# A change to a kernel

A Trainium2 kernel in raw Bass. Each change is traced through the code before it is run; then its result is given, and at the end why.

## The inputs

From the reference program:

~~~python
D_MODEL = 1024
BATCH = 1
SEQ = 256
DEPTH = 2
HEAD_DIM = 64
MLA_HEADS = D_MODEL // 2 // HEAD_DIM
MLA_NOPE = 64
MLA_ROPE = 32
MLA_QK = MLA_NOPE + MLA_ROPE
MLA_V = HEAD_DIM
Q_LORA = 3 * D_MODEL // 8
KV_LORA = D_MODEL // 4
ROPE_THETA = 10000.0
Q_BLOCK = 128
DIL_HEADS = D_MODEL // 2 // HEAD_DIM
DIL_HD = HEAD_DIM
DIL_PATTERNS = ((128, 1), (512, 4), (2048, 16))
DIL_Q_BLOCK = 64
N_BUCKETS = 32
MAX_DIST = 1024
MIX_WIDTH = MLA_HEADS * MLA_V + DIL_HEADS * DIL_HD
IN_SPLITS = (Q_LORA, KV_LORA, MLA_ROPE, DIL_HEADS * DIL_HD, DIL_HEADS * DIL_HD, DIL_HEADS * DIL_HD)
IN_WIDTH = sum(IN_SPLITS)
D_FF = 2816
CONV_W = 3
EPS = 1e-6
GRID_W = 64
CTX_LEN = 256
ATTN_W = D_MODEL // 2
N_Q_HEADS = ATTN_W // HEAD_DIM
N_KV_HEADS = max(1, N_Q_HEADS // 4)
GQA_GROUP = N_Q_HEADS // N_KV_HEADS
KV_W = N_KV_HEADS * HEAD_DIM
ROPE_AXIS_DIM = HEAD_DIM // 2
FOURIER_W = D_MODEL // 4
FOURIER_GROUPS = 4
FOURIER_GROUP_DIM = FOURIER_W // FOURIER_GROUPS
HYENA_BANDS = 16
def setup_inputs(seed=0):
    out = dict(first_inputs(seed))
    for name, value in second_inputs(seed + 1).items():
        if name != "x":
            out[name + "_2"] = value
    return out
def setup_inputs(seed=0):
    import zlib
    import numpy as np
    out = dict(_drawn_inputs(seed))
    spreads = {}
    factors = {'attn_norm': 7.655,
     'g_cq': 8.0,
     'g_ckv': 8.0,
     'g_mla_q': 8.0,
     'g_mla_k': 8.0,
     'g_dil_q': 8.0,
     'g_dil_k': 8.0,
     'conv_b': 5.238,
     'g_pre_mix_2': 3.54,
     'g_post_mix_2': 16.594,
     'g_post_ffn_2': 20.339,
     'g_q_2': 8.0,
     'g_k_2': 8.0,
     'b_hy_conv_2': 30.431,
     'hy_b1_2': 6.263,
     'hy_fr1_2': 8.0,
     'hy_b2_2': 4.174,
     'hy_fr2_2': 8.0,
     'b_ffn_conv_2': 7.129,
     'g_pre_ffn_2': 3.62}
    for name, (base, spread) in spreads.items():
        noise = np.random.default_rng([zlib.crc32(name.encode()), seed]).standard_normal(out[name].shape)
        drawn = base * np.exp(spread * noise) if base else spread * noise
        out[name] = jnp.asarray(drawn.astype(out[name].dtype))
    for name, factor in factors.items():
        out[name] = (out[name] * factor).astype(out[name].dtype)
    return out
~~~

## The kernel

This version passes the check below. Parts that the changes do not touch are left out, as marked.

~~~python
from contextlib import ExitStack
import numpy as np
import concourse.bass as bass
from concourse import mybir
F32 = mybir.dt.float32
I32 = mybir.dt.int32
FR = mybir.dt.float32r
ALU = mybir.AluOpType
ACT = mybir.ActivationFunctionType
AX_X = mybir.AxisListType.X
P = 128
SEQ, D, L = 256, 1024, 2
KD = D // P
NT = SEQ // P
# ... lines 15 to 31 left out
PIECES = 3
# ... lines 33 to 46 left out
def constants():
# ... lines 48 to 83 left out
    row, col = np.repeat(np.arange(4), 64), np.tile(np.arange(64), 4)
# ... lines 85 to 89 left out
def build(nc, A, out, known):
# ... lines 91 to 95 left out
    with ctx:
        ring = sb("ring", [P, SLOTS, CH])
        xs = sb("xs", [P, 4, D])
        hH = sb("hH", [P, KD, 512], FR)
        hL = sb("hL", [P, KD, 512], FR)
# ... lines 101 to 107 left out
        ss = sb("ss", [P, 16])
        rr = sb("rr", [P, 16])
# ... lines 110 to 116 left out
        root = sb("root", [P, 16])
# ... lines 118 to 143 left out
        xn = view(scr, D, 2, D)
# ... lines 145 to 175 left out
        PSV = ctx.enter_context(nc.psum_tensor("psv", [P, 4, 512], F32))
# ... lines 177 to 179 left out
        feat_high = sem("feat_high")
        feat_split = sem("feat_split")
# ... lines 182 to 185 left out
        V_free = sem("V_free")
# ... lines 187 to 212 left out
        root_ready = sem("root_ready")
# ... lines 214 to 218 left out
        rows_normalised = sem("rows_normalised")
# ... lines 220 to 242 left out
        FULL = {"V": V_full, "S": S_full}
        FREE = {"V": V_free, "S": S_free}
# ... lines 245 to 248 left out
        def mark(cat, *key, by=1):
            count[cat] = count.get(cat, 0) + by
            marks[(cat,) + key] = count[cat]
            if cat in ("V_free", "S_free"):
                marks[(cat,) + key] = marks[("n", cat[0]) + key] + 1
            return by
        def at(cat, *key):
            return known.get((cat,) + key, 1)
        def bank(kind, *key):
            n = known.get(("n", kind) + key, 0)
            return (PSV if kind == "V" else PSS)[:, n % 4, :]
        tab_dram = nc.dram_tensor("bias_scratch", [HEADS, 512], F32, kind="Internal").ap()
# ... lines 261 to 266 left out
            return S2[:, 2048 + (i % 4) * 512:2560 + (i % 4) * 512]
        def cbuf(i):
            return S2[:, (i % 8) * 512:(i % 8) * 512 + 512]
        def col(name, k, rows=P):
            c = COL[name] + k
            return colp[0:rows, c:c + 1]
        def kt_cols(w, c0, n):
            return w[:, c0:c0 + n].rearrange("(k p) n -> p k n", p=P)
        chunks = []
        freed = []
        pieces = []
        first_piece = {}
        raws = [0]
        section = [0]
        def add_raw(w, c0, n):
            kin = w.shape[0] // P
            h = (kin + 1) // 2
            v = kt_cols(w, c0, n)
            chunks.append((kin, n, [((slice(0, h), slice(0, n)), v[:, 0:h, :]),
                                    ((slice(h, kin), slice(0, n)), v[:, h:kin, :])]))
# ... lines 287 to 326 left out
        MOD1 = [{"start": [], "pairs": {0: 0, 2: 1, 4: 2, 6: 3}, "ffn": [4]},
# ... lines 328 to 451 left out
        def _(pe):
# ... lines 453 to 456 left out
            def open_(kind, *key):
# ... lines 458 to 460 left out
                if n >= 4:
                    pe.wait_ge(FREE[kind], n - 3)
# ... lines 463 to 484 left out
            def keep_clock(kind, n, width=256):
                b = (PSV if kind == "V" else PSS)[:, nth[kind] % 4, :]
                if n and nth[kind] >= 4:
                    pe.wait_ge(FREE[kind], nth[kind] - 3)
                for _ in range(n):
                    settle(mm(b[:, 0:width], ident[:, :], colp[:, 0:width] if width > P else ident[:, :]))
            def accum(o, pairs, kind=None, key=()):
                n = len(pairs)
                for k, (a, b) in enumerate(pairs):
                    ins = mm(o, a, b, start=(k == 0), stop=(k == n - 1))
                    if k == n - 1 and kind:
                        ins.then_inc(FULL[kind], mark(kind + "_full", *key))
                    else:
                        settle(ins)
            def transposes(kind, key, pairs, rows=P):
                b = open_(kind, *key)
                for k, (src, cols) in enumerate(pairs):
                    ins = pe.transpose(b[0:src.shape[-1], cols], src, ident[0:rows, 0:rows])
                    if k < len(pairs) - 1:
                        settle(ins)
                ins.then_inc(FULL[kind], mark(kind + "_full", *key))
            def to_features(ph, tiles, l=0, cs=(), spare=()):
                tiles = list(tiles)
                steps = len(cs) + 1 if cs else 0
                for i in range(max(len(tiles), steps)):
                    if i < steps:
                        modulation_step(l, cs, i)
                    if i >= len(tiles):
                        continue
                    t = tiles[i]
# ... lines 515 to 523 stand in the diff
            def project(src, w, n, tiles, key, c0=0, kinds="VS"):
                for t in tiles:
                    kind = kinds[t % 2]
                    b = open_(kind, *key, t)
                    accum(b[:, 0:n], [(src[:, k, t * P:(t + 1) * P], w[:, k, c0:c0 + n]) for k in range(w.shape[1])],
                          kind, key + (t,))
            def piece_order(banks, n, tail):
                m = n - PIECES if tail else n
# ... lines 532 to 535 left out
                    owed.append(piece_used)
                ws = []
                for b in banks:
                    for q in range(m, n):
                        if len(ws) < n - m:
# ... lines 541 to 560 stand in the diff
            def attention(ph, units, l=0, mods={}, heads=None):
                n = len(units) // 2
                for p in range(n + 2):
                    if heads and p in (2, 3):
                        heads(p - 2)
# ... lines 566 to 568 left out
                    if p < n:
                        two = (2 * p, 2 * p + 1)
                        kind = "V" if units[2 * p]["bias"] is not None else "S"
                        b = [open_(kind, ph, "score", i) for i in two]
                        segs = len(units[2 * p]["scores"])
                        order = [(m, k) for k in range(segs) for m in (0, 1)] if units[2 * p]["half"] else [(m, k) for m in (0, 1) for k in range(segs)]
                        for m, k in order:
                            q, ky, c = units[two[m]]["scores"][k]
                            ins = mm(b[m][:, c], q, ky)
                            if k == segs - 1:
                                ins.then_inc(FULL[kind], mark(kind + "_full", ph, "score", two[m]))
# ... lines 580 to 601 left out
            def modulation_step(l, cs, i):
                if i == 0:
                    pe.wait_ge(cond_silu, at("cond_silu", "all"))
                    pe.wait_ge(cond_pads, at("cond_pads", "fold"))
                if i < len(cs):
                    modulation_row(l, cs[i])
                if i:
                    modulation_col(l, cs[i - 1])
# ... lines 610 to 649 left out
                        accum(b[:, HYW:512], [(dftF[:, t, SEQ + f * P:SEQ + (f + 1) * P], hdif[:, t, :]) for t in range(NT)],
                              "V", (ph, "KF", f))
            def ffn(ph, ntok, tiles, act):
                for j in range(NJ):
# ... lines 654 to 660 stand in the diff
                        pe.wait_ge(act_split, at("act_split", ph, j))
                    c, n = slice(t * P, (t + 1) * P), slice(h * 512, (h + 1) * 512)
                    ins = mm3(b[:, :], (hH[:, j % KD, c], hL[:, j % KD, c]), (w[0][:, 0, n], w[1][:, 0, n]), j == 0, j == NJ - 1)
                    if j == NJ - 1:
                        ins.then_inc(FULL[kind], mark(kind + "_full", ph, "down", t, h))
            pe.wait_ge(ident_in, at("ident_in", "all"))
            keep_clock("V", 20, P)
            pe.wait_ge(rows_in, at("rows_in", "all"))
            for g in range(0, NGRP, 4):
                transposes("V", ("cols", g), [(stage[:, g + k, :], slice(k * P, k * P + P)) for k in range(min(4, NGRP - g))])
            for l in range(L):
                ph = ("b1", l)
                to_features(ph + ("mix",), range(NT), 0, MOD1[l]["start"])
                if l == 0:
                    pe.wait_ge(table_in, at("table_in", "all"))
                    pe.wait_ge(ones_written, at("ones_written", "all"))
# ... lines 677 to 685 stand in the diff
                        transposes("VS"[t], (ph, "lat", base, t),
                                   [(lat[:, t, off + k * P:off + (k + 1) * P], slice(k * P, k * P + P)) for k in range(kin)])
                project_split(range(NT), [512] * NT, (ph, "in", 3))
                for base, kin, n in ((0, 3, 384), (3, 2, 512)):
                    pe.wait_ge(V_free, at("V_free", ph, "lat", base, 0))
                    pe.wait_ge(S_free, at("S_free", ph, "lat", base, 1))
                    for c in range(2):
                        if base == 0 or c == 0:
                            w = chunk()
                        project(latT[:, base:base + kin, :], w, n, range(NT), (ph, "lift", base, c), c0=n * c if base else 0, kinds="SS")
# ... lines 696 to 699 left out
                if l == 0:
                    pe.wait_ge(table_spread, at("table_spread", "all"))
                    for h in range(HEADS):
                        src = bands[0][:, h, :] if h < 5 else bands[5][:, h - 5, :]
                        ins = mm(open_("VS"[h % 2], "band", h)[:, 0:TOEP], flip, src)
                        ins.then_inc(FULL["VS"[h % 2]], mark("VS"[h % 2] + "_full", "band", h))
                project_split(range(NT), [512] * NT, (ph, "in", 4))
                pe.wait_ge(dil_heads, at("dil_heads", ph))
                for t in range(NT):
                    for g in range(2):
                        transposes("VS"[g], (ph, "dT", t, g),
                                   [(dqk[:, t, 8 * g + 2 * k:8 * g + 2 * k + 2, :].rearrange("p a b -> p (a b)"),
                                     slice(k * P, k * P + P)) for k in range(4)])
                def mla_transposes(t):
                    pe.wait_ge(mla_heads, at("mla_heads", ph))
                    for g in range(4):
                        transposes("VS"[g % 2], (ph, "qkT", t, g), [(qk[:, t, 4 * g + k, :], slice(k * P, k * P + P)) for k in range(4)])
                pe.wait_ge(V_free, at("V_free", ph, "dT", 1, 0))
                pe.wait_ge(S_free, at("S_free", ph, "dT", 1, 1))
                attention(ph, units1, 0, MOD1[l]["pairs"], mla_transposes)
                pe.wait_ge(V_free, at("V_free", ph, "pv", 15))
# ... lines 721 to 727 stand in the diff
                last = l == L - 1
                nt = 2 if last else 4
                ntok = nt * P
                def gate_rows(which):
                    for v in range(nt // 2):
                        keep_clock("V", 2 if v else 5)
# ... lines 734 to 747 left out
                for s in range(nt // 2):
                    for t in range(NT):
                        pe.wait_ge(FREE["VS"[t]], at("VS"[t] + "_free", ph, "kvf", 2 * s + t))
# ... lines 751 to 821 left out
        def _(sp):
            sp.dma_start(xs[:, 0, :], A["x"][0, 0:P, :]).then_inc(x_in, mark("x_in", "all", by=16))
            sp.dma_start(xs[:, 1, :], A["x"][0, P:SEQ, :]).then_inc(x_in, mark("x_in", "all", by=16))
            sp.dma_start(ident[:, :], A["k_ident"]).then_inc(ident_in, mark("ident_in", "all", by=16))
            parameter_rows(sp, 0)
            for i, (kin, n, parts) in enumerate(chunks):
# ... lines 828 to 834 left out
                for (ks, cs, *rows), src in parts:
                    sp.dma_start(v[rows[0] if rows else slice(0, P), ks, cs], src).then_inc(loaded[i % SLOTS], 16)
        def ffn_products(gp, ph, ntok, act):
            def product(j):
# ... lines 839 to 841 left out
                if j == 0 and ph[0] == "b2":
                    gp.wait_ge(V_free, at("V_free", ph, "gate", 1, ntok // SEQ - 1, 1))
                gp.wait_ge(V_free, at("V_free", ph, "up", j, 1))
                gp.tensor_tensor(act[:, j, 0:ntok], cbuf(2 * j)[:, 0:ntok], cbuf(2 * j + 1)[:, 0:ntok], ALU.mult).then_inc(ffn_act, mark("ffn_act", ph, j))
            def split(j):
                gp.wait_ge(ffn_act, at("ffn_act", ph, j))
                if j == 0:
                    gp.wait_ge(V_full, at("V_full", ph, "up", NJ - 1, 1))
                if j >= KD:
                    gp.wait_ge(piece_used, first_piece[ph, "down"] + j - KD + 1)
# ... lines 852 to 854 left out
                gp.tensor_tensor(lo, a, hi.bitcast(F32), ALU.subtract).then_inc(act_split, mark("act_split", ph, j))
# ... lines 856 to 862 left out
        def _(gp):
# ... lines 864 to 880 left out
            for l in range(L):
                if l:
                    gp.wait_ge(mla_heads, at("mla_heads", ("b1", l - 1)))
# ... lines 884 to 896 left out
                if l == L - 1:
                    gp.wait_ge(V_free, at("V_free", ("b1", l), "out", 1, 1))
# ... lines 899 to 912 left out
            gp.wait_ge(residual_updated, at("residual_updated", ("b2", L - 1), "ffn", 1))
# ... lines 914 to 917 left out
        def _(v):
# ... lines 919 to 924 left out
            def told(cat, *key):
                by = mark(cat, *key)
                newest[0], newest[1] = SEM[cat], marks[(cat,) + key]
                return by
            def wrap(x, k, r):
                v.tensor_scalar(k, x, INV2PI, MAGIC, ALU.mult, ALU.add).then_inc(vector_step, step())
                v.wait_ge(vector_step, steps[0])
                v.tensor_scalar(k, k, MAGIC, None, ALU.subtract).then_inc(vector_step, step())
# ... lines 933 to 939 left out
            def inverse(dst, x, roots):
                t = nwt[:, 0:size(dst)]
                if len(dst.shape) == 3:
                    t = t.rearrange("p (t h) -> p t h", h=dst.shape[2])
                v.reciprocal(dst, roots).then_inc(vector_step, step())
                v.wait_ge(vector_step, steps[0])
                v.tensor_tensor(t, dst, dst, ALU.mult).then_inc(vector_step, step())
                v.wait_ge(vector_step, steps[0])
                v.scalar_tensor_tensor(t, t, -0.5, x, ALU.mult, ALU.mult).then_inc(vector_step, step())
                v.wait_ge(vector_step, steps[0])
                v.scalar_tensor_tensor(dst, t, 1.5, dst, ALU.add, ALU.mult).then_inc(vector_step, step())
                v.wait_ge(vector_step, steps[0])
            split_n = [0]
            def splits_to(q, ahead=PIECES - 1):
                q = same_section(q, min(q + ahead, len(pieces) - 1))
                while split_n[0] <= q:
                    p = split_n[0]
                    split_n[0] += 1
                    raw, hi, lo = piece_views(p)
                    v.wait_ge(piece_high, p + 1)
                    v.tensor_tensor(lo, raw, hi.bitcast(F32), ALU.subtract).then_inc(piece_split, told("piece_split", p))
            def split_out(dst, src, cat, *key):
                k, c = dst
                v.tensor_copy(hH[:, k, c], src).then_inc(vector_step, step())
                v.wait_ge(vector_step, steps[0])
                return v.tensor_tensor(hL[:, k, c], src, hH[:, k, c].bitcast(F32), ALU.subtract).then_inc(SEM[cat], told(cat, *key))
            def to_features(ph, tiles, gain, shift=None, mod=(0, ()), before=None):
                tiles = list(tiles)
                for i in range(len(tiles) + 2):
                    if i < len(tiles):
                        t = tiles[i]
                        if before:
                            before(t)
                        v.wait_ge(root_ready, at("root_ready", ph, t))
                        inverse(rr[:, t:t + 1], ss[:, t:t + 1], root[:, t:t + 1])
                        v.tensor_scalar(xn[:, t % 2, :], xs[:, t, :], rr[:, t:t + 1], None, ALU.mult).then_inc(rows_normalised, told("rows_normalised", ph, t))
                    if i == 1 and ph == ("b1", 0, "mix"):
                        columns()
                        v.wait_ge(V_free, at("V_free", "cols", 4))
                    if i >= 1:
                        modulation_step(*mod, i - 1)
                    if 1 <= i <= len(tiles):
                        t = tiles[i - 1]
                        if i >= 3:
                            v.wait_ge(feat_split, at("feat_split", ph, tiles[i - 3]))
                        v.wait_ge(V_full, at("V_full", ph, "hT", t))
                        b = bank("V", ph, "hT", t)
                        for k in range(4):
                            o, src = raw_h[:, t % 2, k, :], b[:, k * P:(k + 1) * P]
                            if shift:
                                ins = v.tensor_scalar(o, src, gain(k, t), shift(k, t), ALU.mult, ALU.add)
                            else:
                                ins = v.tensor_scalar(o, src, gain(k, t), None, ALU.mult)
                        ins.then_inc(V_free, told("V_free", ph, "hT", t))
                    if i >= 2:
                        t = tiles[i - 2]
                        c = slice(t * P, (t + 1) * P)
                        v.wait_ge(feat_high, at("feat_high", ph, t))
# ... lines 998 to 1003 stand in the diff
                        return
                    for h in range(2):
                        v.wait_ge(FULL["VS"[t]], at("VS"[t] + "_full", ph, "down", t, h))
                        b = bank("VS"[t], ph, "down", t, h)
                        x = xs[:, t, h * 512:(h + 1) * 512]
                        v.tensor_tensor(x, x, b[:, :], ALU.add).then_inc(FREE["VS"[t]], told("VS"[t] + "_free", ph, "down", t, h))
                return add
# ... lines 1011 to 1064 left out
            def modulation_step(l, cs, i):
                if i > len(cs) or not cs:
                    return
                if i:
                    v.wait_ge(V_full, at("V_full", "modcol", l, cs[i - 1]))
                if i < len(cs):
                    modulation_row(l, cs[i])
                if i:
                    modulation_col(l, cs[i - 1])
            def modulation_row(l, c):
                v.wait_ge(V_full, at("V_full", "modrow", l, c))
                v.tensor_copy(mrow[:, :], bank("V", "modrow", l, c)).then_inc(V_free, told("V_free", "modrow", l, c))
# ... lines 1077 to 1079 left out
                v.tensor_tensor(modc[:, l, :, 4 * c:4 * c + 4], bank("V", "modcol", l, c)[:, 0:8].rearrange("p (m v) -> p v m", v=2),
                                colp[:, m:m + 4].unsqueeze(1).to_broadcast([P, 2, 4]), ALU.add).then_inc(V_free, told("V_free", "modcol", l, c))
            def hyena_filter(l, part):
# ... lines 1083 to 1087 left out
                    v.tensor_scalar(ha[0:64, :], bank("V", ph, h)[0:64, 0:SEQ], col(bn, l, 64), col(fn, l, 64),
                                    ALU.add, ALU.mult).then_inc(V_free, told("V_free", ph, h))
                    v.wait_ge(V_free, at("V_free", ph, h))
                    wrap(ha[0:64, :], hk[0:64, :], ha[0:64, :]).then_inc(sine_arg, told("sine_arg", ph, part + 1))
                if part == 2:
# ... lines 1093 to 1095 left out
                        v.tensor_tensor(hfil[:, t, :], bank("V", ph, "h3", t), decay[:, t, :], ALU.mult).then_inc(V_free, told("V_free", ph, "h3", t))
                    v.wait_ge(V_free, at("V_free", ph, "h3", 1))
                    v.tensor_tensor(hsum[:, :, :], hfil[:, :, 0:HYW], hfil[:, :, HYW:512], ALU.add).then_inc(vector_step, step())
                    v.tensor_tensor(hdif[:, :, :], hfil[:, :, 0:HYW], hfil[:, :, HYW:512], ALU.subtract).then_inc(vector_step, step())
# ... lines 1100 to 1110 left out
                        v.tensor_copy(KFL[l][:, f_, :, :], bank("V", ph, "KF", f_).rearrange("p (r c) -> p r c", r=2)).then_inc(V_free, told("V_free", ph, "KF", f_))
            def ffn_taps(ph, ntok, wname, l):
                for j in range(NJ):
# ... lines 1114 to 1116 left out
                    for g in range(2):
                        splits_to(first_piece[ph, "up"] + 2 * j + g)
                        v.wait_ge(V_full, at("V_full", ph, "up", j, g))
# ... lines 1120 to 1122 left out
                        taps(b[g], cbuf(2 * j + g)[:, 0:ntok], ntok, col(wname, l * 132 + u), None, True).then_inc(vector_step, step())
                        k.append(steps[0])
                    for g in range(2):
                        u = j + g * NJ
                        v.wait_ge(vector_step, k[g])
                        taps(b[g], cbuf(2 * j + g)[:, 0:ntok], ntok, None, col(wname, l * 132 + 88 + u), False).then_inc(V_free, told("V_free", ph, "up", j, g))
            def rotate(x1, x2, tab, tmp):
# ... lines 1130 to 1134 left out
                v.tensor_tensor(x1, tmp[0], tmp[1], ALU.subtract).then_inc(vector_step, step())
                return v.tensor_tensor(x2, tmp[2], tmp[3], ALU.add)
            def columns(*_):
                for g in range(0, NGRP, 4):
                    n = min(4, NGRP - g) * P
                    v.wait_ge(V_full, at("V_full", "cols", g))
                    v.tensor_copy(colp[:, g * P:g * P + n], bank("V", "cols", g)[:, 0:n]).then_inc(V_free, told("V_free", "cols", g))
            def table_and_angles():
                v.wait_ge(V_full, at("V_full", "table"))
                v.tensor_copy(tabrow, bank("V", "table")[0:HEADS, :]).then_inc(V_free, told("V_free", "table"))
# ... lines 1145 to 1155 left out
                v.tensor_tensor(rcs[:, 0, :, :], rcs[:, 0, :, :], rcs[:, 0, :, :], ALU.mult).then_inc(vector_step, step())
                v.wait_ge(vector_step, steps[0])
                v.tensor_scalar(rcs[:, 0, :, :], rcs[:, 0, :, :], -2.0, 1.0, ALU.mult, ALU.add).then_inc(vector_step, step())
            v.wait_ge(ident_in, at("ident_in", "all"))
            v.tensor_reduce(fold[:, :], ident[:, :].rearrange("p (j v) -> p v j", j=4)[:, 0:2, :], AX_X, ALU.add).then_inc(cond_pads, mark("cond_pads", "fold"))
# ... lines 1161 to 1168 stand in the diff
                    splits_to(first_piece[ph, "in", i] + 3)
                    v.wait_ge(V_full, at("V_full", ph, "in", i, 0))
                    b = bank("V", ph, "in", i, 0)
                    v.tensor_copy(o, b[:, :].rearrange("p (h d) -> p h d", h=8)).then_inc(V_free, told("V_free", ph, "in", i, 0))
                splits_to(first_piece[ph, "in", 0] + 3)
                v.wait_ge(V_full, at("V_full", ph, "in", 0, 0))
                b = bank("V", ph, "in", 0, 0)
                v.tensor_copy(lat[:, 0, 0:QL], b[:, 0:QL]).then_inc(V_free, told("V_free", ph, "in", 0, 0))
                splits_to(first_piece[ph, "in", 1] + 3)
# ... lines 1178 to 1180 left out
                v.tensor_copy(qk[:, 0, 8:16, 64:96], b[:, KVL:KVL + ROPE].unsqueeze(1).to_broadcast([P, 8, ROPE])).then_inc(V_free, told("V_free", ph, "in", 1, 0))
                splits_to(first_piece[ph, "in", 2])
                v.wait_ge(root_ready, at("root_ready", ph, "lat", 3, 1))
                inverse(rr[:, 8:12], ss[:, 8:12], root[:, 8:12])
                for base, off, n in ((0, 0, QL), (3, QL, KVL)):
                    c = 8 + (2 if base else 0)
                    for t in range(NT):
                        x = lat[:, t, off:off + n]
                        v.tensor_scalar(x, x, rr[:, c + t:c + t + 1], None, ALU.mult).then_inc(latent_norm, told("latent_norm", ph, base, t))
# ... lines 1190 to 1216 left out
                        v.tensor_copy(toep[:, h, :], bank("V", "band", h)[:, 0:TOEP]).then_inc(V_free, told("V_free", "band", h))
# ... lines 1218 to 1229 left out
                for t in range(NT):
                    v.wait_ge(V_full, at("V_full", ph, "dT", t, 0))
                    b = bank("V", ph, "dT", t, 0)
                    v.tensor_scalar(dT[:, 0:4, t * P:(t + 1) * P], b[:, :].rearrange("p (k n) -> p k n", k=4),
                                         col("g_dil_q", l), None, ALU.mult).then_inc(V_free, told("V_free", ph, "dT", t, 0))
# ... lines 1235 to 1243 left out
                attention(ph, units1, 0, MOD1[l]["pairs"], mla_columns)
                for c in range(2):
                    splits_to(first_piece[ph, "out", c] + 3, 0 if c else 2)
                    for t in range(NT if c == 0 else 0):
                        v.wait_ge(V_full, at("V_full", ph, "out", c, t))
                        b = bank("V", ph, "out", c, t)
                        x = xs[:, t, c * 512:(c + 1) * 512]
                        v.tensor_tensor(x, x, b[:, :], ALU.add).then_inc(V_free, told("V_free", ph, "out", c, t))
                def add_out(t):
# ... lines 1253 to 1260 stand in the diff
                ph = ("b2", l)
                last = l == L - 1
                nt = 2 if last else 4
                ntok = nt * P
                if l == 0:
                    v.wait_ge(block2_in, at("block2_in", "all"))
                    for t in range(NT):
                        add_down(("b1", L - 1))(t)
# ... lines 1269 to 1286 left out
                            v.tensor_copy(gg[:, s, h * 512:(h + 1) * 512], b[:, :]).then_inc(V_free, told("V_free", ph, "gate", w, s, h))
                def post(stage_, tiles):
                    for t in tiles:
                        v.wait_ge(root_ready, at("root_ready", ph, "post", stage_, t))
                        inverse(rr[:, 4 + t:5 + t], ss[:, 4 + t:5 + t], root[:, 4 + t:5 + t])
                        v.scalar_tensor_tensor(mixo[:, t, :], mixo[:, t, :], rr[:, 4 + t:5 + t], gg[:, t // 2, :], ALU.mult, ALU.mult).then_inc(vector_step, step())
                        v.wait_ge(vector_step, steps[0])
                        v.tensor_tensor(xs[:, t, :], xs[:, t, :], mixo[:, t, :], ALU.add).then_inc(residual_updated, told("residual_updated", ph, stage_, t))
# ... lines 1295 to 1312 left out
                for m in range(6):
# ... lines 1314 to 1318 left out
                    taps(b, c, ntok, col("w_hy_conv_2", 18 * l + m), None, True).then_inc(vector_step, step())
                    v.wait_ge(vector_step, steps[0])
                    taps(b, c, ntok, None, col("w_hy_conv_2", 18 * l + 12 + m), False).then_inc(V_free, told("V_free", ph, "hy", m))
# ... lines 1322 to 1361 left out
                    v.tensor_copy(uT.rearrange("p t c -> p (t c)"), b[:, :]).then_inc(V_free, told("V_free", ph, "uT", s))
# ... lines 1363 to 1391 left out
                    v.tensor_copy(bqT[:, 0:4, t * P:(t + 1) * P], b[:, :].rearrange("p (k n) -> p k n", k=4)).then_inc(V_free, told("V_free", ph, "bqT", t))
# ... lines 1393 to 1399 left out
                            v.tensor_copy(mixo[:, t, c * 512:(c + 1) * 512], b[:, :]).then_inc(V_free, told("V_free", ph, "out", c, t))
                        if c == 1:
                            post("mix", [t])
                v.wait_ge(residual_updated, at("residual_updated", ph, "mix", nt - 1))
# ... lines 1404 to 1412 left out
                        v.tensor_copy(mixo[:, t, h * 512:(h + 1) * 512], b[:, :]).then_inc(V_free, told("V_free", ph, "down", t, h))
                    post("ffn", [t])
                v.wait_ge(residual_updated, at("residual_updated", ph, "ffn", nt - 1))
                modulation(1, MOD2[l]["end"])
        @block.scalar
        def _(ac):
            def copy(o, i, scale=None, bias=None):
                if bias is not None:
                    return ac.activation(o, i, ACT.Identity, scale=scale, bias=bias)
                if scale is not None:
                    return ac.activation(o, i, ACT.Copy, scale=scale)
                return ac.activation(o, i, ACT.Copy)
            split_n = [0]
            def splits_to(q, ahead=PIECES - 1):
                q = same_section(q, min(q + ahead, len(pieces) - 1))
                while split_n[0] <= q:
                    p = split_n[0]
                    split_n[0] += 1
                    raw, hi, lo = piece_views(p)
                    i = pieces[p][0]
                    if pieces[p - 1][0] != i or p == 0:
                        ac.wait_ge(loaded[i % SLOTS], 32 * (i // SLOTS + 1))
                    if p >= PIECES:
                        ac.wait_ge(piece_used, p - PIECES + 1)
                    copy(hi, raw).then_inc(piece_high, mark("piece_high", p))
            squared = []
            def sumsq(x, n, c, *key):
# ... lines 1440 to 1442 left out
                ac.activation(junk[:, 0:n], x, ACT.Square, accum_out=ss[:, c:c + 1]).then_inc(sum_of_squares, mark("sum_of_squares", *key))
                ac.wait_ge(sum_of_squares, at("sum_of_squares", *key))
                ac.activation(root[:, c:c + 1], ss[:, c:c + 1], ACT.Sqrt, scale=1.0 / n, bias=eps_col[:, 0:1])
                ac.activation(ss[:, c:c + 1], ss[:, c:c + 1], ACT.Identity, scale=1.0 / n, bias=eps_col[:, 0:1]).then_inc(root_ready, mark("root_ready", *key))
            def head_root(h_, x, n, cq, *key):
                e = (HD, MQK).index(n) + 1
                for f, o in ((ACT.Sqrt, h_), (ACT.Identity, x)):
                    if cq:
# ... lines 1451 to 1456 stand in the diff
                    b = bank("S", ph, "hT", t)
                    if t >= 2:
                        ac.wait_ge(feat_split, at("feat_split", ph, t - 2))
                    for k in range(4):
                        ins = copy(raw_h[:, t % 2, 4 + k, :], b[:, k * P:(k + 1) * P], gain(4 + k, t),
                                   shift(4 + k, t) if shift else None)
                    ins.then_inc(S_free, mark("S_free", ph, "hT", t))
                    ac.wait_ge(S_free, at("S_free", ph, "hT", t))
                    ac.wait_ge(V_free, at("V_free", ph, "hT", t))
                    copy(hH[:, :, t * P:(t + 1) * P], raw_h[:, t % 2, :, :]).then_inc(feat_high, mark("feat_high", ph, t))
            def attention(ph, units, heads=None):
                n = len(units) // 2
                for p in range(n + 1):
# ... lines 1470 to 1490 left out
                    for j in (2 * p - 2, 2 * p - 1) if p >= 1 else ():
# ... lines 1492 to 1494 left out
                        copy(pT(j), bank("S", ph, "pT", j)).then_inc(S_free, mark("S_free", ph, "pT", j))
            def ffn_centre(ph, ntok, wname, bname, l):
                for j in range(NJ + 1):
# ... lines 1498 to 1505 left out
                    if j < NJ:
                        for g in range(2):
                            splits_to(first_piece[ph, "up"] + 2 * j + g)
                            ac.wait_ge(V_full, at("V_full", ph, "up", j, g))
# ... lines 1510 to 1513 left out
                            ac.activation(cbuf(2 * j + g)[:, 0:ntok], b[:, 0:ntok], ACT.Identity,
                                              scale=col(wname, l * 132 + 44 + u), bias=col(bname, l * 44 + u)).then_inc(centre_tap, mark("centre_tap", ph, j, g))
                    if j >= 1:
                        ac.wait_ge(V_free, at("V_free", ph, "up", j - 1, 1))
                        o = cbuf(2 * (j - 1))[:, 0:ntok]
                        ac.activation(o, o, ACT.Silu).then_inc(silu_done, mark("silu_done", ph, j - 1))
            parameter_rows(ac, 1)
            ac.wait_ge(x_in, at("x_in", "all"))
            for l in range(L):
                ph = ("b1", l)
                for t in range(NT):
# ... lines 1525 to 1534 stand in the diff
                def input_rows(i, o):
                    splits_to(first_piece[ph, "in", i] + 3)
                    ac.wait_ge(S_full, at("S_full", ph, "in", i, 1))
                    b = bank("S", ph, "in", i, 1)
                    copy(o, b[:, :].rearrange("p (h d) -> p h d", h=8)).then_inc(S_free, mark("S_free", ph, "in", i, 1))
                splits_to(first_piece[ph, "in", 0] + 3)
                ac.wait_ge(S_full, at("S_full", ph, "in", 0, 1))
                b = bank("S", ph, "in", 0, 1)
                copy(lat[:, 1, 0:QL], b[:, 0:QL]).then_inc(S_free, mark("S_free", ph, "in", 0, 1))
                splits_to(first_piece[ph, "in", 1] + 3)
                ac.wait_ge(S_full, at("S_full", ph, "in", 1, 1))
                b = bank("S", ph, "in", 1, 1)
                copy(lat[:, 1, QL:QL + KVL], b[:, 0:KVL])
                copy(qk[:, 1, 8:16, 64:96], b[:, KVL:KVL + ROPE].unsqueeze(1).to_broadcast([P, 8, ROPE])).then_inc(S_free, mark("S_free", ph, "in", 1, 1))
                for base, off, n in ((0, 0, QL), (3, QL, KVL)):
                    for t in range(NT):
                        ac.wait_ge(FREE["VS"[t]], at("VS"[t] + "_free", ph, "in", 1 if base else 0, t))
# ... lines 1552 to 1566 left out
                for c in range(2):
                    for t in range(NT):
                        ac.wait_ge(S_full, at("S_full", ph, "lift", 0, c, t))
                        b = bank("S", ph, "lift", 0, c, t)
                        copy(qk[:, t, 4 * c:4 * c + 4, :], b[:, 0:384].rearrange("p (h d) -> p h d", h=4)).then_inc(S_free, mark("S_free", ph, "lift", 0, c, t))
                for c in range(2):
                    for t in range(NT):
# ... lines 1574 to 1576 left out
                        copy(vh[:, t, 4 * c:4 * c + 4, :], bh[:, :, 64:128]).then_inc(S_free, mark("S_free", ph, "lift", 3, c, t))
# ... lines 1578 to 1582 left out
                if l == 0:
                    for h in range(1, HEADS, 2):
                        ac.wait_ge(S_full, at("S_full", "band", h))
                        copy(toep[:, h, :], bank("S", "band", h)[:, 0:TOEP]).then_inc(S_free, mark("S_free", "band", h))
# ... lines 1587 to 1589 left out
                for t in range(NT):
                    ac.wait_ge(S_full, at("S_full", ph, "dT", t, 1))
                    b = bank("S", ph, "dT", t, 1)
                    copy(dT[:, 4:8, t * P:(t + 1) * P], b[:, :].rearrange("p (k n) -> p k n", k=4), col("g_dil_k", l)).then_inc(S_free, mark("S_free", ph, "dT", t, 1))
                splits_to(first_piece[ph, "out", 0], 1)
                def mla_columns(t):
                    for g in (1, 3):
                        ac.wait_ge(S_full, at("S_full", ph, "qkT", t, g))
                        b = bank("S", ph, "qkT", t, g)
                        copy(qkT[0:MQK, 4 * g:4 * g + 4, t * P:(t + 1) * P], b[0:MQK, :].rearrange("p (k n) -> p k n", k=4),
                             gmc[0:MQK, l, g // 2:g // 2 + 1]).then_inc(S_free, mark("S_free", ph, "qkT", t, g))
                attention(ph, units1, mla_columns)
                splits_to(first_piece[ph, "out", 1] + 3, 0)
# ... lines 1603 to 1609 stand in the diff
                ph = ("b2", l)
                last = l == L - 1
                nt = 2 if last else 4
                ntok = nt * P
                ac.wait_ge(modulation_ready, at("modulation_ready", ph))
                for t in range(4):
                    if l:
                        ac.wait_ge(residual_updated, at("residual_updated", ("b2", l - 1), "ffn", t))
                    elif t < 2:
                        ac.wait_ge(FREE["VS"[t]], at("VS"[t] + "_free", ("b1", L - 1), "down", t, 1))
# ... lines 1620 to 1638 left out
                for m in range(6):
# ... lines 1640 to 1642 left out
                    ac.activation(hy[:, m, 0:ntok], b[:, 0:ntok], ACT.Identity, scale=col("w_hy_conv_2", 18 * l + 6 + m),
                                      bias=col("b_hy_conv_2", 6 * l + m)).then_inc(centre_tap, mark("centre_tap", ph, "hy", m))
# ... lines 1645 to 1655 left out
                for s in range(nt // 2):
                    for f_ in range(2):
                        ac.wait_ge(S_full, at("S_full", ph, "fl", s, f_))
                        b = bank("S", ph, "fl", s, f_)
                        copy(fg[:, f_, :], b[:, :]).then_inc(S_free, mark("S_free", ph, "fl", s, f_))
                    ac.wait_ge(S_full, at("S_full", ph, "fd", s))
                    b = bank("S", ph, "fd", s)
                    copy(fy.rearrange("p f n -> p (f n)"), b[:, :]).then_inc(S_free, mark("S_free", ph, "fd", s))
                splits_to(first_piece[ph, "out", 0])
                for t in range(4):
                    ac.wait_ge(S_full, at("S_full", ph, "bkT", t))
                    b = bank("S", ph, "bkT", t)
                    copy(bqT[:, 4, t * P:(t + 1) * P], b[:, 0:P]).then_inc(S_free, mark("S_free", ph, "bkT", t))
                attention(ph, units2[l])
                def branch(what, stage_):
                    for c in range(2 if what == "out" else 0):
                        splits_to(first_piece[ph, "out", c] + 3, 0 if c else 2)
                        for t in range(1, nt if c == 0 else 1, 2):
                            ac.wait_ge(S_full, at("S_full", ph, what, c, t))
                            copy(mixo[:, t, 0:512], bank("S", ph, what, c, t)).then_inc(S_free, mark("S_free", ph, what, c, t))
                    for t in range(nt):
                        keys = [(c, (ph, what, c, t) if what == "out" else (ph, what, t, c)) for c in range(2)]
                        for c, key in keys[1 if what == "out" else 0:] if t % 2 else []:
                            ac.wait_ge(S_full, at("S_full", *key))
                            copy(mixo[:, t, c * 512:(c + 1) * 512], bank("S", *key)).then_inc(S_free, mark("S_free", *key))
                        for c, key in keys:
                            ac.wait_ge(FREE["VS"[t % 2]], at("VS"[t % 2] + "_free", *key))
                        sumsq(mixo[:, t, :], D, 4 + t, ph, "post", stage_, t)
                branch("out", "mix")
                for t in range(nt):
                    ac.wait_ge(residual_updated, at("residual_updated", ph, "mix", t))
# ... lines 1687 to 1711 left out
~~~

## The check

Each version is built for the chip and then run in the instruction-level simulator with its race detector on. The run must end, and the outputs must be finite and agree with the reference within bounds. A version can fail by a data race, a semaphore race, a deadlock, NaN or inf, wrong values, a read of memory that it has not written, or a refusal by the build. The simulator fills memory that was never written with NaN and refuses most reads of bytes that still belong to an earlier tile.

## Change 1, to the kernel above

~~~diff
--- before.py
+++ after.py
@@ -515,9 +515,15 @@
                     if i < len(spare):
                         keep_clock("S", spare[i])
                     pe.wait_ge(rows_normalised, at("rows_normalised", ph, t))
-                    for kind, k0 in (("S", 4), ("V", 0)):
+                    for kind, k0 in (("V", 0), ("S", 4)) if ph[0] == "b1" else (("S", 4), ("V", 0)):
                         transposes(kind, (ph, "hT", t), [(xn[:, t % 2, (k0 + k) * P:(k0 + k + 1) * P], slice(k * P, k * P + P))
                                                         for k in range(4)])
+            def have_rows(ph, t, q):
+                if q % 2 == 0:
+                    pe.wait_ge(feat_split, at("feat_split", ph, t, 2 * q + 1))
+                else:
+                    kind = "VS"[q // 2]
+                    pe.wait_ge(FREE[kind], at(kind + "_free", ph, "hT", t))
             def have_features(ph, tiles, spare=0):
                 keep_clock("V", spare)
                 pe.wait_ge(feat_split, at("feat_split", ph, tiles[-1]))
@@ -541,20 +547,24 @@
                             ws.append(piece())
                         yield b, q, ws[q - m]
                 owed.extend([piece_used] * (n - m))
-            def project_split(tiles, ns, key, kinds="VS", off=0, tail=False):
+            def project_split(tiles, ns, key, kinds="VS", off=0, tail=False, head=None):
                 banks = [(t, kinds[t % 2], open_(kinds[t % 2], *key, t), n) for t, n in zip(tiles, ns)]
                 for bank_, q, w in piece_order(banks, KD // 2, tail):
                     t, kind, b, n = bank_
+                    if head:
+                        have_rows(head, t, q)
                     for k in range(2):
                         c = slice(off + t * P, off + (t + 1) * P)
                         ins = mm3(b[:, 0:n], (hH[:, 2 * q + k, c], hL[:, 2 * q + k, c]), (w[0][:, k, 0:n], w[1][:, k, 0:n]),
                                   q == 0 and k == 0, q == KD // 2 - 1 and k == 1)
                     if q == KD // 2 - 1:
                         ins.then_inc(FULL[kind], mark(kind + "_full", *key, t))
-            def tile_split(ntok, *key):
+            def tile_split(ntok, *key, head=None):
                 w = piece()
                 b = open_("V", *key)
                 for k in range(KD):
+                    if head and k % 2 == 0:
+                        have_rows(head, NT - 1, k // 2)
                     ins = mm3(b[:, 0:ntok], (w[0][:, k, :], w[1][:, k, :]), (hH[:, k, 0:ntok], hL[:, k, 0:ntok]), k == 0, k == KD - 1)
                 ins.then_inc(V_full, mark("V_full", *key))
                 owed.append(piece_used)
@@ -654,7 +664,7 @@
                     if ph == ("b1", L - 1) and j in FILTER_AT:
                         hyena_filter(*FILTER_AT[j])
                     for g in range(2):
-                        tile_split(ntok, ph, "up", j, g)
+                        tile_split(ntok, ph, "up", j, g, head=ph + ("ffn",) if ph[0] == "b1" and (j, g) == (0, 0) else None)
                 banks = [(t, h, "VS"[t % 2], open_("VS"[t % 2], ph, "down", t, h)) for t in tiles for h in range(2)]
                 for (t, h, kind, b), j, w in piece_order(banks, NJ, True):
                     if (t, h) == (0, 0):
@@ -677,9 +687,9 @@
                     ins = mm(open_("V", "table")[0:HEADS, 0:512], relb, hot)
                     ins.then_inc(V_full, mark("V_full", "table"))
                 pe.wait_ge(V_free, at("V_free", "cols", 4))
-                have_features(ph + ("mix",), range(NT), (6, 4)[l])
+                keep_clock("V", (6, 2)[l])
                 for i, n in enumerate((QL, KVL + ROPE, 512)):
-                    project_split(range(NT), [n] * NT, (ph, "in", i))
+                    project_split(range(NT), [n] * NT, (ph, "in", i), head=ph + ("mix",) if i == 0 else None)
                 for kin, base, off in ((3, 0, 0), (2, 3, QL)):
                     for t in range(NT):
                         pe.wait_ge(latent_norm, at("latent_norm", ph, base, t))
@@ -721,7 +731,7 @@
                 for c in range(2):
                     project_split(range(NT), [512] * NT, (ph, "out", c), "VV", SEQ, tail=c == 1)
                 to_features(ph + ("ffn",), range(NT), 0, MOD1[l]["ffn"])
-                have_features(ph + ("ffn",), range(NT), 4)
+                keep_clock("V", 2)
                 ffn(ph, SEQ, range(NT), act1)
             for l in range(L):
                 ph = ("b2", l)
@@ -998,6 +1008,34 @@
                         v.tensor_tensor(hL[:, :, c], raw_h[:, t % 2, :, :], hH[:, :, c].bitcast(F32), ALU.subtract).then_inc(feat_split, told("feat_split", ph, t))
                 for i in range(len(tiles) + 1, len(mod[1]) + 1):
                     modulation_step(*mod, i)
+            def to_features1(ph, gain, mod, before, early):
+                for i in range(NT + 1):
+                    if i < NT:
+                        if before:
+                            before(i)
+                        if i == 1 and early is not None:
+                            splits_to(early, 0)
+                        v.wait_ge(root_ready, at("root_ready", ph, i))
+                        inverse(rr[:, i:i + 1], ss[:, i:i + 1], root[:, i:i + 1])
+                        v.tensor_scalar(xn[:, i, :], xs[:, i, :], rr[:, i:i + 1], None, ALU.mult).then_inc(rows_normalised, told("rows_normalised", ph, i))
+                    if i == 1 and ph == ("b1", 0, "mix"):
+                        columns()
+                        v.wait_ge(V_free, at("V_free", "cols", 4))
+                    if i >= 1:
+                        modulation_step(*mod, i - 1)
+                        t = i - 1
+                        for k in range(KD):
+                            kind = "V" if k < 4 else "S"
+                            o = hL[:, k, t * P:(t + 1) * P]
+                            v.wait_ge(feat_high, at("feat_high", ph, t, k))
+                            ins = v.scalar_tensor_tensor(o, bank(kind, ph, "hT", t)[:, k % 4 * P:(k % 4 + 1) * P], gain(k),
+                                                         hH[:, k, t * P:(t + 1) * P].bitcast(F32), ALU.mult, ALU.subtract)
+                            if k in (1, 5):
+                                ins.then_inc(feat_split, told("feat_split", ph, t, k))
+                            if k in (3, 7):
+                                ins.then_inc(FREE[kind], told(kind + "_free", ph, "hT", t))
+                for i in range(NT, len(mod[1]) + 1):
+                    modulation_step(*mod, i)
             def add_down(ph):
                 def add(t):
                     if t >= NT:
@@ -1161,8 +1199,8 @@
             v.wait_ge(x_in, at("x_in", "all"))
             for l in range(L):
                 ph = ("b1", l)
-                to_features(ph + ("mix",), range(NT), lambda k, t: col("attn_norm", l * 8 + k), mod=(0, MOD1[l]["start"]),
-                            before=add_down(("b1", l - 1)) if l else None)
+                to_features1(ph + ("mix",), lambda k: col("attn_norm", l * 8 + k), (0, MOD1[l]["start"]),
+                             add_down(("b1", l - 1)) if l else None, first_piece[ph, "in", 0] if l else None)
                 if l == 0:
                     table_and_angles()
                 def input_rows(i, o):
@@ -1253,8 +1291,7 @@
                     v.wait_ge(V_full, at("V_full", ph, "out", 1, t))
                     x = xs[:, t, 512:D]
                     v.tensor_tensor(x, x, bank("V", ph, "out", 1, t), ALU.add).then_inc(V_free, told("V_free", ph, "out", 1, t))
-                to_features(ph + ("ffn",), range(NT), lambda k, t: col("ffn_norm", l * 8 + k),
-                            mod=(0, MOD1[l]["ffn"]), before=add_out)
+                to_features1(ph + ("ffn",), lambda k: col("ffn_norm", l * 8 + k), (0, MOD1[l]["ffn"]), add_out, first_piece[ph, "up"])
                 ffn_taps(ph, SEQ, "conv_w", l)
                 splits_to(first_piece[ph, "down"] + NJ - 1, 0)
             for l in range(L):
@@ -1451,6 +1488,14 @@
                         ac.activation(o[:, :, 0:cq], x[:, :, 0:cq], f, scale=1.0, bias=eps_col[:, e:e + 1])
                     ins = ac.activation(o[:, :, cq:], x[:, :, cq:], f, scale=1.0 / n, bias=eps_col[:, 0:1])
                 ins.then_inc(head_roots, mark("head_roots", *key))
+            def to_features1(ph, gain):
+                for t in range(NT):
+                    for k in range(KD):
+                        kind = "V" if k < 4 else "S"
+                        if k % 4 == 0:
+                            ac.wait_ge(FULL[kind], at(kind + "_full", ph, "hT", t))
+                        copy(hH[:, k, t * P:(t + 1) * P], bank(kind, ph, "hT", t)[:, k % 4 * P:(k % 4 + 1) * P],
+                             gain(k)).then_inc(feat_high, mark("feat_high", ph, t, k))
             def to_features(ph, tiles, gain, shift=None):
                 for t in tiles:
                     ac.wait_ge(S_full, at("S_full", ph, "hT", t))
@@ -1525,10 +1570,12 @@
                     if l:
                         ac.wait_ge(FREE["VS"[t]], at("VS"[t] + "_free", ("b1", l - 1), "down", t, 1))
                     sumsq(xs[:, t, :], D, t, ph + ("mix",), t)
+                    if l and t == 0:
+                        splits_to(first_piece[ph, "in", 0], 1)
                 if l == 0:
                     ac.wait_ge(V_free, at("V_free", "cols", 4))
                     ac.activation(csil[:, :, 0:2].rearrange("p k c -> p c k"), colp[:, COL["c_2"]:COL["c_2"] + 16].rearrange("p (c k) -> p c k", c=2), ACT.Silu).then_inc(cond_silu, mark("cond_silu", "all"))
-                to_features(ph + ("mix",), range(NT), lambda k, t: col("attn_norm", l * 8 + k))
+                to_features1(ph + ("mix",), lambda k: col("attn_norm", l * 8 + k))
                 if l == 0:
                     ac.wait_ge(sine_arg, at("sine_arg", "rope"))
                     ac.activation(rcs[:, :, :, :].rearrange("p a b c -> p (a b c)"), sarg.rearrange("p a b c -> p (a b c)"), ACT.Sin).then_inc(sine_done, mark("sine_done", "rope"))
@@ -1603,7 +1650,9 @@
                 for t in range(NT):
                     ac.wait_ge(V_free, at("V_free", ph, "out", 1, t))
                     sumsq(xs[:, t, :], D, t, ph + ("ffn",), t)
-                to_features(ph + ("ffn",), range(NT), lambda k, t: col("ffn_norm", l * 8 + k))
+                    if t == 0:
+                        splits_to(first_piece[ph, "up"], 1)
+                to_features1(ph + ("ffn",), lambda k: col("ffn_norm", l * 8 + k))
                 ffn_centre(ph, SEQ, "conv_w", "conv_b", l)
                 splits_to(first_piece[ph, "down"] + NJ - 1, 0)
             for l in range(L):
~~~

### Trace

**Step 1. The diff, hunk by hunk.**
- PE `to_features`: for "b1", V is transposed before S. New `have_rows` waits on `feat_split`, `V_free` or `S_free` by q.
- `project_split` and `tile_split` gain `head`, which calls `have_rows`.
- `ffn`: only the first up tile passes `head`.
- Two `have_features` calls become `keep_clock("V", …)`.
- Vector `to_features1`: writes `xn`, then `hL` straight from PSUM and `hH`. It increments `feat_split` at k=1,5, `V_free` at k=3 and `S_free` at k=7. It adds an early `splits_to`.
- Scalar `to_features1`: eight copies from PSUM into `hH`, each incrementing `feat_high`. Ahead of that call, Scalar gains an early `splits_to(…, 1)` after the `sumsq` of row tile 0.
- Block 2 keeps the old `to_features`.

**Step 2. Does `have_rows` cover the k that each q reads?** The q-th piece reads k=2q and 2q+1.
- q=0 waits for `feat_split` (t,1), covering k=0,1.
- q=1 waits for V_free of hT t, incremented at k=3.
- q=2 waits for `feat_split` (t,5).
- q=3 waits for S_free, incremented at k=7.

The Vector queue is FIFO, and each `hL` op waits for `feat_high` (ph,t,k), so `hH` is covered through the same chain. `tile_split` reads both tiles but waits only for t=1. Tile 0's eight ops stand earlier in that queue, so tile 1's values cover them. The later pieces of `in` 0, 1 and 2, and later up tiles, follow on PE. Each key is marked exactly where it is waited on.

**Step 3. Are the values the same?** Before, `raw_h` was bank times gain, `hH` its rounding and `hL` the remainder. Now Scalar writes `hH` as `copy(…, gain(k))`, and Vector forms `bank*gain - hH.bitcast(F32)`, the same remainder. The Vector op has one PSUM tensor, one SBUF tensor and a [P,1] scalar, all starting at partition 0. That keeps within the rule of at most one PSUM tensor input. `colp` is ready at l=0: Scalar waits for `V_free` of cols 4 before the call, and Vector runs `columns()` and waits at i=1.

**Step 4. Are old bytes of `hH`, `hL` and `xn` still in use?** Scalar's first `hH` write waits for V_full of hT t, and its k=4 write for S_full. PE matmuls complete in program order, so earlier reads of these columns by `down` or `in` are over. The GpSimd split of `hH` was consumed through `act_split` before that. Vector's `hL` write follows through `feat_high`. The next `xn` write comes after feat_high (t,7), which implies both transposes are done. The out projection uses the columns from SEQ upward.

**Step 5. Are the semaphore values in order, now that Vector increments S_free for b1's hT?** At l=0, hT takes S indices 0 and 1 if nothing opened S earlier. S index 2 is `in` 0, t=1. Scalar frees that after S_full, whose q=3 matmul waited for S_free of hT 1, so the two engines are chained. Before the ffn, Scalar frees the pT banks earlier in its own queue than feat_high k=4, which Vector waits for. For l=1, Vector frees both `down` halves in `before(1)`, ahead of hT 0. Each hand-over has a wait.

V order in ffn at l=0: PE opens out rows, modrow, hT0, modcol, hT1. Vector at i=1 frees out(1,1), modrow and hT0; at i=2 it frees modcol and hT1. The two orders match. The trailing loop begins at step 2, where the main loop of steps 0 and 1 ended.

**Step 6. Do the early splits deadlock?** Let F be the first piece. Scalar needs `piece_used` of F-2, then F-1. The `tail` of three pieces leaves increments in `owed`, for later PE instructions. Can PE issue those while Scalar waits?
- Scalar has already issued root_ready 0 through `sumsq`.
- Vector at i=0 needs only that before rows_normalised 0, and the early split comes at i=1.
- PE can then open V hT0: its V_free wait concerns a bank four openings back, freed by `before(0)` or earlier.
- Its four transposes call `settle` on three. The body of `settle` is left out, but its uses fit paying one owed increment each; two suffice.

Scalar then publishes piece_high F+1 and Vector splits F. Tile 1 proceeds: Vector frees out(1,1) or down(1,1) in `before(1)` ahead of its split wait. For `in` 0, PE may wait for F+1 until Vector leaves `to_features1`, whose remaining inputs are transposes and modulation already issued. The cycle stays open.

**Step 7. Can PE overwrite a bank still read?** V_free comes after k=3, which required Scalar's feat_high (t,3), so both readers have finished. The same holds for S at k=7. `keep_clock` waits for `nth - 3`, the free of the previous owner of its bank.

**Step 8. Two engines on one PSUM bank.** Scalar reads block k+1 of the V bank while Vector, released by `feat_high` k, reads block k. After Scalar's k=0 increment nothing orders its k=1 read against Vector's k=0 read. The same occurs in S for k=4..7. The Trainium skill's PSUM page counts reads by ScalarE and VectorE in one bank and quadrant as a collision, even at disjoint columns. On silicon that is a real hazard. The bytes are disjoint and no side writes, so it is no race in the ordinary sense. Whether the detector counts reads against reads cannot be read from these lines. This remains the main open risk.

**Step 9. Leftover names.** `at` defaults to 1, so an old b1 key still waited for in an omitted part would give a weak wait. No printed line uses one.

**Step 10. Forecast.** Data flow, counts, slots and early splits close. The riskiest new access is the paired read of an hT bank by Scalar and Vector; its data order is closed by `v.wait_ge(feat_high, at("feat_high", ph, t, k))`, while the bank-level overlap is unguarded. A pass is the likelier result, with a PSUM bank conflict as the leading alternative.

Verdict before the run: it passes the check (chance of passing: 62 in 100).

### Result

The version failed with a data race.

~~~text
PsumBankConflict: PSUM bank conflict (core 0): DVE READ(psv) and the earlier Activation READ(psv) both use PSUM bank 2, partitions 0-31, and nothing orders them: the earlier instruction is Activation instruction #30 and engine DVE is only synchronized with Activation instructions through #27.
Prior Instruction I-15477 : ACT Activation out=[dt.float32r@hH_set+1536:[[4096, 128], [1, 128]]] in=[dt.float32@psv_set+1408:[[2048, 128], [1, 128]], 0, dt.float32@colp_set+3:[[1024, 128], [1, 1]], 0] func=ActivationFunctionType.Copy  update:S[feat_high]++1
Current Instruction I-11806 : DVE TensorScalarPtr wait:S[feat_high]>=1 out=[dt.float32r@hL_set:[[4096, 128], [1, 128]]] in=[dt.float32@psv_set+1024:[[2048, 128], [1, 128]], dt.float32@colp_set:[[1024, 128], [1, 1]], dt.float32@hH_set:[[4096, 128], [1, 128]]] op0=AluOpType.mult reverse0=False op1=AluOpType.subtract reverse1=False apply_transpose=False is_tensor_scalar_addr=False is_scalar_tensor_tensor=True is_tensor_tensor_scan=False negate_second_output=False 
~~~

## Trying a fix

Step 8 found this. DVE, released by `feat_high` for k=0, reads `psv` bank 2 from +1024 while Activation #30 reads +1408, block 3; DVE is synchronized only through #27. Vector must wait for each bank's last Scalar copy: k=3 for V, k=7 for S.

~~~diff
--- before.py
+++ after.py
@@ -1028,5 +1028,5 @@
                             kind = "V" if k < 4 else "S"
                             o = hL[:, k, t * P:(t + 1) * P]
-                            v.wait_ge(feat_high, at("feat_high", ph, t, k))
+                            v.wait_ge(feat_high, at("feat_high", ph, t, k // 4 * 4 + 3))
                             ins = v.scalar_tensor_tensor(o, bank(kind, ph, "hT", t)[:, k % 4 * P:(k % 4 + 1) * P], gain(k),
                                                          hH[:, k, t * P:(t + 1) * P].bitcast(F32), ALU.mult, ALU.subtract)
~~~

Each hT bank now passes from PE to Scalar and then to Vector, for V and S alike. The waited keys are marked, and Scalar's four copies of a bank need only its FULL count, so no wait cycle is added. Increments and frees keep their order. What remains is a fault that the conflict hid, above all in the early splits or the shared S_free; a pass is likely. Chance of passing: 79 in 100.

The patched version passed the check.

The run confirms that waiting at k=3 and k=7 cures the conflict; it was not run on a chip. Scalar's and Vector's work on one hT bank no longer overlaps, and `feat_split` at k=1 now follows four copies. "Vector must wait" is too strong: making Scalar wait between blocks also orders the reads. "Each hT bank" holds for b1; in block 2 Vector reads V and Scalar S.

## Why change 1 failed

The deciding rule is on the Trainium skill's PSUM page: two engines may not access one bank and quadrant together, reads included, even at disjoint columns. Before the change each hT bank had one reader.

A run on a chip would be harmed if the reads overlap: that page measured ScalarE-read with VectorE-read raising `PSUM_COLLISION`, with wrong data for readers. This kernel on a chip: not run.

The trace in hindsight. Step 8 reached the exact hazard and cited the rule that counts reads. It kept it as the main open risk but discounted it because "the bytes are disjoint and no side writes, so it is no race in the ordinary sense". That weighed byte overlap where the rule goes by bank and quadrant. It also left open whether the detector counts reads against reads; the message, a READ against a READ, shows that it does. Step 10 rightly called the overlap "unguarded" but still forecast a pass; that forecast and the verdict are false.

The replaced code showed the discipline. In the old `to_features`, Vector alone read the V bank and Scalar alone the S bank. Both wrote `raw_h`, and the high and low split read that SBUF copy. The change gave each bank two readers and a wait for one column block only; the patched version moves that wait behind Scalar's last read of the bank.

Step 7 asked only whether PE could overwrite a bank before both readers finished. That lifetime check holds but says nothing of the two readers meeting.

To carry over. When a change lets two engines access one PSUM bank, by reads or writes, check their order by bank and quadrant, not by bytes: within one quadrant of the bank, every access of one engine has to be ordered before or after every access of the other. Making the second reader wait for the first one's last read does that, and so do waits in both directions, block by block. A one-way handoff per column block leaves the first reader's next read free to collide although nobody writes.
